# A change to a kernel

A Trainium2 kernel in raw Bass. Each change is traced through the code before it is run; then its result is given, and at the end why.

## The inputs

From the reference program:

~~~python
D_MODEL = 1024
BATCH = 1
SEQ = 2048
DEPTH = 1
CHUNK = 64
HEAD_DIM = 64
EPS = 1e-6
A_HEADS = 8
A_KV_HEADS = 2
A_GROUP = A_HEADS // A_KV_HEADS
WINDOW = 128
WINDOW_CHUNKS = WINDOW // CHUNK
B_HEADS = 8
Q_RANK = 256
KV_RANK = 128
IDX_HEADS = 4
IDX_DIM = 64
TOPK_MAX = 256
B_QBLOCK = 128
D_MIX = A_HEADS * HEAD_DIM + B_HEADS * HEAD_DIM
D_FF = -(-8 * D_MODEL // (3 * 256)) * 256
IN_SIZES = (A_HEADS * HEAD_DIM,
            A_KV_HEADS * HEAD_DIM,
            A_KV_HEADS * HEAD_DIM,
            Q_RANK,
            KV_RANK,
            IDX_DIM,
            IDX_HEADS)
D_IN = sum(IN_SIZES)
kernel_name = "hymba_swa_sink_dsa_alibi_sandwich_adaln"
_drawn_inputs = setup_inputs
def setup_inputs(seed: int = 0) -> dict:
    key = jax.random.key(seed)
    ks = jax.random.split(key, 20)
    f32 = jnp.float32
    def nrm(k, shape, scale):
        return jax.random.normal(k, shape, f32) * scale
    def gain(k, n):
        return 1.0 + 0.05 * jax.random.normal(k, (DEPTH, n), f32)
    return {
        "x": jax.random.normal(ks[0], (BATCH, SEQ, D_MODEL), f32),
        "c": jax.random.normal(ks[1], (BATCH, D_MODEL), f32),
        "w_ada": nrm(ks[2], (DEPTH, D_MODEL, 6 * D_MODEL), 0.5 * D_MODEL ** -0.5),
        "b_ada": nrm(ks[3], (DEPTH, 6 * D_MODEL), 0.01),
        "g_pre_mix": gain(ks[4], D_MODEL),
        "g_post_mix": gain(ks[5], D_MODEL),
        "w_in": nrm(ks[6], (DEPTH, D_MODEL, D_IN), D_MODEL ** -0.5),
        "q_norm_g": gain(ks[7], Q_RANK),
        "kv_norm_g": gain(ks[8], KV_RANK),
        "w_uq": nrm(ks[9], (DEPTH, Q_RANK, B_HEADS * HEAD_DIM), Q_RANK ** -0.5),
        "w_qidx": nrm(ks[10], (DEPTH, Q_RANK, IDX_HEADS * IDX_DIM), Q_RANK ** -0.5),
        "w_ukv": nrm(ks[11], (DEPTH, KV_RANK, 2 * HEAD_DIM), KV_RANK ** -0.5),
        "a_sinks": nrm(ks[12], (DEPTH, A_HEADS), 0.5),
        "w_o": nrm(ks[13], (DEPTH, D_MIX, D_MODEL), D_MIX ** -0.5),
        "g_pre_ffn": gain(ks[14], D_MODEL),
        "g_post_ffn": gain(ks[15], D_MODEL),
        "w_gate_up": nrm(ks[16], (DEPTH, D_MODEL, 2 * D_FF), D_MODEL ** -0.5),
        "w_down": nrm(ks[17], (DEPTH, D_FF, D_MODEL), D_FF ** -0.5),
    }
def setup_inputs(seed=0):
    import zlib
    import numpy as np
    out = dict(_drawn_inputs(seed))
    spreads = {}
    factors = {'g_post_mix': 3.341,
     'kv_norm_g': 4.01,
     'a_sinks': 8.0,
     'g_pre_ffn': 3.076,
     'g_post_ffn': 3.94}
    for name, (base, spread) in spreads.items():
        noise = np.random.default_rng([zlib.crc32(name.encode()), seed]).standard_normal(out[name].shape)
        drawn = base * np.exp(spread * noise) if base else spread * noise
        out[name] = __import__('jax').numpy.asarray(drawn.astype(out[name].dtype))
    for name, factor in factors.items():
        out[name] = (out[name] * factor).astype(out[name].dtype)
    return out
~~~

## The kernel

This version passes the check below. Parts that the changes do not touch are left out, as marked.

~~~python
from contextlib import ExitStack
import concourse.bass as bass
from concourse import mybir
F32 = mybir.dt.float32
F32R = mybir.dt.float32r
BF16 = mybir.dt.bfloat16
F16 = mybir.dt.float16
I32 = mybir.dt.int32
ALU = mybir.AluOpType
ACT = mybir.ActivationFunctionType
AX = mybir.AxisListType
P = 128
D = 1024
T = 2048
KD = D // P
CHUNK = 64
HD = 64
HEADS = 8
A_KV = 2
Q_RANK = 256
KV_RANK = 128
IDX_HEADS = 4
TOPK = 256
# ... lines 24 to 26 left out
NB = T // P
# ... lines 28 to 31 left out
LOWEST = -3.0e38
C_KA, C_VA, C_CQ, C_CKV, C_KI, C_WI = 512, 640, 768, 1024, 1152, 1216
BANK = 512
# ... lines 35 to 38 left out
class Resident:
    def __init__(self, ctx, nc):
        def sb(name, shape):
            return ctx.enter_context(nc.sbuf_tensor(name, shape, F32))
# ... lines 43 to 47 left out
        self.w_uk2 = sb("w_uk2", [P, 2 * HD])
        self.w_uv = sb("w_uv", [P, HD])
# ... lines 50 to 53 left out
        self.weights_in = ctx.enter_context(nc.semaphore("weights_in"))
        self.w_in_loaded = ctx.enter_context(nc.semaphore("w_in_loaded"))
        self.x_loaded = ctx.enter_context(nc.semaphore("x_loaded"))
def modulation(nc, w, shared):
    with ExitStack() as ctx:
        def sb(name, shape, dt=F32):
            return ctx.enter_context(nc.sbuf_tensor(name, shape, dt))
        def sem(name):
            return ctx.enter_context(nc.semaphore(name))
        NCH = 2 * D // BANK
# ... lines 64 to 71 left out
        scale = sb("scale1", [P, D])
        ps = ctx.enter_context(nc.psum_tensor("mod_ps", [P, NCH, BANK], F32))
# ... lines 74 to 109 left out
        def _(dve):
# ... lines 111 to 122 left out
            for n in range(NCH):
                dve.wait_ge(prod, n + 1)
                at = slice((n % 2) * BANK, (n % 2 + 1) * BANK)
# ... lines 126 to 133 left out
        def _(pe):
            pe.wait_ge(wide, KD)
            for n in range(NCH):
                pe.wait_ge(wada_in[n], 16)
                for k in range(KD):
                    mm = nc.tensor.matmul(ps[:, n, :], cwide[:, k, :], wada[:, n, k, :],
# ... lines 140 to 154 stand in the diff
def mixing_steps():
    steps = ([("norm", 0), ("transposes", 0)] + [("proj", 0, c) for c in range(5)]
# ... lines 157 to 202 stand in the diff
LAG = {"scalar": {"mod": 0, "mod_rows": 1, "transposes": 0, "proj": 0, "latent": 1, "latent_up": 1, "queries": 1},
       "vector": {"norm": 1, "latent": 2, "latent_up": 2, "queries": 2}}
WORK_USES = {"mod": lambda s: 1, "mod_rows": lambda s: 1, "transposes": lambda s: 2, "proj": lambda s: (s[2] + 1) % 2, "latent": lambda s: 2,
             "latent_up": lambda s: 1, "queries": lambda s: 1,
             "scores": lambda s: IDX_HEADS * len(key_chunks("B", s[1]))}
SPLITS = {"latent": 2, "latent_up": 3, "queries": 2}
def engine_order(engine):
    steps, beside = mixing_steps()
# ... lines 211 to 231 left out
def key_chunks(kind, b):
    cols = P * len(key_tiles(kind, b))
    return [(o, min(BANK, cols - o)) for o in range(0, cols, BANK)]
class Plan:
    def __init__(self):
        self.steps = mixing_steps()[0]
        self.heads = [s[1:4] for s in self.steps if s[0] == "head"]
        self.head_no = {h: i for i, h in enumerate(self.heads)}
        self.chunk0, self.group0 = [], []
        m = t = 0
        for kind, b, h in self.heads:
# ... lines 243 to 265 left out
def mixing(nc, w, shared):
    plan = Plan()
    with ExitStack() as ctx:
        def sb(name, shape, dt=F32):
            return ctx.enter_context(nc.sbuf_tensor(name, shape, dt))
        def psum(name, shape):
            return ctx.enter_context(nc.psum_tensor(name, shape, F32))
        def sem(name):
            return ctx.enter_context(nc.semaphore(name))
        w_in, w_uq, w_qi, w_uk2, w_uv = shared.w_in, shared.w_uq, shared.w_qi, shared.w_uk2, shared.w_uv
        pre, gq, gkv, sink, x_in = shared.pre, shared.gq, shared.gkv, shared.sink, shared.x_in
        weights_in, x_loaded = shared.weights_in, shared.x_loaded
        ident = sb("ident", [P, P])
        neg_half = sb("neg_half", [P, 1])
        ndist = sb("ndist", [P, T], F16)
        bias_a = sb("bias_a", [P, 2 * P])
        bias_v = sb("bias_v", [P, 2 * P])
# ... lines 283 to 288 left out
        q_hi = {"A": sb("qa_hi", [P, HEADS, P], F32R), "B": sb("qb_hi", [P, HEADS, P], F32R)}
        q_lo = {"A": sb("qa_lo", [P, HEADS, P], F32R), "B": sb("qb_lo", [P, HEADS, P], F32R)}
        qi_hi = sb("qi_hi", [P, IDX_HEADS, P], F32R)
        qi_lo = sb("qi_lo", [P, IDX_HEADS, P], F32R)
        raw = sb("raw_heads", [P, 4, P])
        k_hi = sb("k_hi", [P, 3, P], F32R)
        h_T = sb("h_T", [P, KD, P])
# ... lines 296 to 315 stand in the diff
        exp_sink = sb("exp_sink", [P, 2, HEADS])
        negmax = sb("negmax", [P, 4])
        total = sb("total", [P, 2, HEADS])
# ... lines 319 to 321 left out
        ada = sb("ada", [P, KD, P])
        mod_cols = sb("mod_cols", [P, MOD_STEPS])
        mod_rows = sb("mod_rows", [MOD_STEPS, P])
# ... lines 325 to 330 stand in the diff
        obank = [psum("obank0", [P, BANK]), psum("obank1", [P, BANK])]
        ada_in = sem("ada_in")
        ada_used = sem("ada_used")
# ... lines 334 to 339 left out
        consts = sem("consts")
        x_ssq = sem("x_ssq")
# ... lines 342 to 352 left out
        relu_used = sem("relu_used")
# ... lines 354 to 356 left out
        exp_done = sem("exp_done")
        pt_full = sem("pt_full")
# ... lines 359 to 364 stand in the diff
        o_stored = sem("o_stored")
        dve_step = sem("dve_step")
        pool_step = sem("pool_step")
# ... lines 368 to 370 left out
        def bias_of(kind, b, o, n):
            if kind == "A":
                return bias_a[:, (P if b == 0 else 0) + o:][:, 0:n]
            if b < 2:
                return bias_v[:, 2 * P - P * (b + 1) + o:][:, 0:n]
            return bias_b[:, o:o + n]
        @block.sync
        def _(sp):
# ... lines 379 to 392 left out
            sp.dma_start(w["mods"].rearrange("r (n p) -> (r n) p", p=P), mod_rows[:]).then_inc(mod_stored, 16)
            sp.wait_ge(mod_stored, 16)
            sp.wait_ge(o_stored, 16 * 2 * NB)
        @block.gpsimd
        def _(pool):
            step = [0]
            def link(ins):
                step[0] += 1
                ins.then_inc(pool_step, 1)
                pool.wait_ge(pool_step, step[0])
# ... lines 403 to 411 stand in the diff
                nc.gpsimd.memset(mod_add, 0.0).then_inc(ada_filled, 1)
                pool.wait_ge(mod_copied, 1)
                pool.wait_ge(affine_in, 16 * AFFINE_LOADS)
                link(nc.gpsimd.tensor_tensor(mod_rows[:], mod_rows[:], mod_bias, ALU.add))
                link(nc.gpsimd.tensor_tensor(mod_rows[:], mod_rows[:], mod_gain, ALU.mult))
                nc.gpsimd.tensor_tensor(mod_rows[:], mod_rows[:], mod_add, ALU.add).then_inc(mod_made, 1)
            pool.wait_ge(weights_in, 16 * N_W)
            for s in plan.steps:
# ... lines 420 to 425 stand in the diff
                if s[0] == "norm":
                    done, out_ready, jobs = x_ssq, x_rstd, ((0, D),)
                else:
                    done, out_ready, jobs = lat_ssq, lat_rstd, ((1, Q_RANK), (2, KV_RANK))
                pool.wait_ge(done, b + 1)
# ... lines 431 to 433 left out
                for j, width in jobs:
                    ins = nc.gpsimd.tensor_tensor(rstd[:, j:j + 1], rstd[:, j:j + 1], neg_half[:], ALU.pow)
# ... lines 436 to 443 left out
        def _(pe):
# ... lines 445 to 473 left out
            def latent(s):
# ... lines 475 to 482 left out
                mm = nc.tensor.transpose(ps[:, 3 * P:4 * P], lat[:, Q_RANK:], ident[:])
                mm.then_inc(work_full, 1)
                ps = next_work(u + 1)
                for j in range(2):
                    mm = nc.tensor.transpose(ps[:, j * P:(j + 1) * P], lat[:, j * P:(j + 1) * P], ident[:])
                mm.then_inc(work_full, 1)
            def latent_up(s):
                b = s[1]
                u = plan.work0[s]
                pe.wait_ge(work_free, plan.work0["latent", b] + 2)
                ps = next_work(u)
# ... lines 494 to 502 stand in the diff
                u = plan.work0[s]
                ps = next_work(u)
                for n in range(4):
                    if kind == "A":
                        pe.wait_ge(work_free, plan.work0["proj", b, 0] + 1)
                        mm = nc.tensor.transpose(ps[:, n * P:(n + 1) * P], pj[:, n * P:(n + 1) * P], ident[:])
# ... lines 509 to 515 stand in the diff
                ps = next_work(plan.work0[s])
                pe.wait_ge(ada_in, 16 * (n + 1))
                for k in range(KD):
                    mm = nc.tensor.matmul(ps[:, 0:1], ada[:, k, :], shared.c_act[:, k:k + 1],
                                          start=(k == 0), stop=(k == KD - 1))
                mm.then_inc(work_full, 1)
            def turn_mod(s):
                u = plan.work0[s]
                ps = next_work(u)
                pe.wait_ge(work_free, plan.work0["mod", MOD_STEPS - 1] + 1)
                nc.tensor.transpose(ps[0:MOD_STEPS, 0:P], mod_cols[:], ident[:]).then_inc(work_full, 1)
            def scores(s):
# ... lines 528 to 537 left out
            def piece(i, c):
# ... lines 539 to 552 left out
                for at, width, keys in spans:
                    out = ps[:, at:at + width]
                    nc.tensor.matmul(out, q_hi[kind][:, h, :], keys, start=True, stop=False)
                    mm = nc.tensor.matmul(out, q_lo[kind][:, h, :], keys, start=False, stop=True)
                mm.then_inc(piece_full, 1)
            def transpose_group(i, g):
                tiles = plan.groups(i)[g]
                t = plan.group0[i] + g
                if g == 0:
                    pe.wait_ge(exp_done, i + 1)
                if t >= 2:
# ... lines 564 to 570 stand in the diff
                tiles = plan.groups(i)[g]
                last = g == len(plan.groups(i)) - 1
                t = plan.group0[i] + g
# ... lines 574 to 577 left out
                for j, kt in enumerate(tiles):
                    v = vb[:, kt, :] if kind == "B" else va[:, kt % 4, HD * (h // 4):HD * (h // 4 + 1)]
                    mm = nc.tensor.matmul(obank[o % 2][:, h * HD:(h + 1) * HD], probT[:, t % 2, j * P:(j + 1) * P], v,
# ... lines 581 to 592 left out
            def head(i):
                n = len(plan.heads)
                pieces = len(key_chunks(*plan.heads[i][0:2])) if i < n else 0
                groups = len(plan.groups(i - 2)) if 2 <= i < n + 2 else 0
                for c in range(max(pieces, groups, 1)):
                    if c < pieces:
                        piece(i, c)
                    if c < groups:
                        transpose_group(i - 2, c)
                    if c == 0 and 3 <= i < n + 3:
                        weighted_values(i - 3, len(plan.groups(i - 3)) - 1)
                    if 1 <= c < groups:
                        weighted_values(i - 2, c - 1)
                if i >= 4:
                    turn_output(i - 4)
# ... lines 608 to 611 left out
            for s in plan.steps:
# ... lines 613 to 628 left out
                elif s[0] == "head":
                    head(i)
                    i += 1
            for j in range(4):
# ... lines 633 to 638 stand in the diff
                return ap.rearrange("p (j t) -> p j t", t=P)
            def norm(s):
# ... lines 641 to 645 left out
                nc.scalar.activation(squares, x_in[:], ACT.Square, accum_out=ssq[:, 0:1]).then_inc(x_ssq, 1)
# ... lines 647 to 650 left out
            def mod(s):
# ... lines 652 to 659 left out
            def turn_mod(s):
# ... lines 661 to 672 left out
                nc.scalar.activation(mod_rows[:], work[u % 2][0:MOD_STEPS, 0:P], ACT.Copy).then_inc(mod_copied, 1)
                act.wait_ge(mod_copied, 1)
# ... lines 675 to 682 stand in the diff
            def proj(s):
                _, b, part = s
# ... lines 685 to 688 left out
                if c == 0:
                    if b:
                        act.wait_ge(lat_ready, 2 * b)
                        act.wait_ge(work_full, plan.work0["queries", "A", b - 1] + 1)
# ... lines 693 to 708 left out
            def latent(s):
# ... lines 710 to 715 left out
                if ("scores", b - 2) in plan.work0:
                    act.wait_ge(relu_used, plan.score0[b - 2] + IDX_HEADS * len(key_chunks("B", b - 2)))
# ... lines 718 to 721 left out
                ps = work[u % 2]
                keys = ps[:, 0:3 * P]
                nc.scalar.activation(ka[0:HD, :, b % 4, :], pairs(keys[0:HD, 0:2 * P]), ACT.Copy)
# ... lines 725 to 733 stand in the diff
                act.wait_ge(work_full, u + 1)
                ps = work[u % 2]
# ... lines 736 to 740 left out
                nc.scalar.activation(raw[:, 0:2, :], pairs(ps[:, 0:2 * P]), ACT.Copy).then_inc(raw_ready, 1)
# ... lines 742 to 747 left out
            def queries(s):
# ... lines 749 to 759 left out
                act.sem_inc(work_free, 1)
            def scores(s):
# ... lines 762 to 767 stand in the diff
                        if r >= 2:
                            act.wait_ge(relu_used, r - 1)
                        nc.scalar.activation(relu[:, r % 2, 0:n], work[u % 2][:, 0:n], ACT.Relu).then_inc(work_free, 1)
                        u += 1
                        r += 1
            def exponent(i):
# ... lines 774 to 788 stand in the diff
                for g, tiles in enumerate(plan.groups(i)):
                    if (g < 2) != first:
                        continue
                    t = plan.group0[i] + g
                    n = P * len(tiles)
                    act.wait_ge(pt_full, t + 1)
                    if t >= 2:
                        act.wait_ge(pv_done, t - 1)
                    nc.scalar.activation(probT[:, t % 2, 0:n], tbank[t % 2][:, 0:n], ACT.Copy).then_inc(pt_ready, 1)
            def copy_output(i):
# ... lines 799 to 801 left out
                o = OUT_ORDER.index((kind, b))
                act.wait_ge(o_turned, o + 1)
# ... lines 804 to 810 stand in the diff
                if 2 <= i < n + 2:
                    copy_transposed(i - 2, True)
                if 1 <= i <= n:
# ... lines 814 to 819 stand in the diff
            for s in engine_order("scalar"):
                if s[0] == "norm":
                    norm(s)
# ... lines 823 to 832 left out
                elif s[0] == "latent_up":
                    latent_up(s)
                elif s[0] == "queries":
                    queries(s)
# ... lines 837 to 843 stand in the diff
        @block.vector
        def _(dve):
            step = [0]
            def link(ins, between=None, third=3):
                step[0] += 1
                done = step[0]
                ins.then_inc(dve_step, 1)
                if between:
                    between(third)
                dve.wait_ge(dve_step, done)
            def norm(s):
# ... lines 855 to 879 left out
            def queries(s):
# ... lines 881 to 885 left out
            def scores(s):
# ... lines 887 to 889 left out
                for o, n in key_chunks("B", b):
                    for h in range(IDX_HEADS):
# ... lines 892 to 917 stand in the diff
                link(nc.vector.tensor_scalar(reject[:], count[:], float(TOPK), bit, ALU.is_lt, ALU.mult),
                     between, 2)
                link(nc.vector.scalar_tensor_tensor(cand[:], cand[:], following, reject[:],
# ... lines 921 to 934 stand in the diff
                    link(nc.vector.scalar_tensor_tensor(need[:], rank[:, L - 1:L], float(TOPK - L), count[:],
                                                        ALU.add, ALU.add))
# ... lines 937 to 940 left out
                if b > 2:
                    dve.wait_ge(piece_read, plan.last_piece("B", b - 1))
                nc.vector.scalar_tensor_tensor(bias_b[:, 0:L], above[:, 0:L], -BIG, ndist[:, T - L:],
                                               ALU.mult, ALU.add).then_inc(bias_ready, 1)
            def logits(i, c):
                kind, b, h = plan.heads[i]
# ... lines 947 to 954 stand in the diff
                    dve.wait_ge(piece_read, m)
# ... lines 956 to 962 stand in the diff
                kind, b, h = plan.heads[i]
                if h < HEADS - 1:
                    return
                o = OUT_ORDER.index((kind, b))
                dve.wait_ge(pv_done, plan.group0[i + 1])
# ... lines 968 to 973 left out
                nc.vector.tensor_tensor(o_norm[:], obank[o % 2][:].rearrange("p (h d) -> p h d", d=HD),
                                        rtotal[:].unsqueeze(2).to_broadcast([P, HEADS, HD]),
                                        ALU.mult).then_inc(o_scaled, 1)
            def own_work(i, pieces, begin, end):
                for part in range(begin, end):
                    if part < pieces:
# ... lines 980 to 989 stand in the diff
                    nonlocal done
# ... lines 991 to 1001 stand in the diff
            nc.vector.tensor_scalar(neg_sink[:], sink[:], -1.0, None, ALU.mult).then_inc(consts, 1)
            for h in range(HEADS):
# ... lines 1004 to 1014 stand in the diff
            nc.vector.memset(bias_v[0:CHUNK, 2 * P - CHUNK:], -BIG).then_inc(consts, 1)
            dve.wait_ge(shared.w_in_loaded, 16)
            for h in range(HEADS):
                mine = w_in[:, :, h * HD:(h + 1) * HD]
                nc.vector.tensor_scalar(mine, mine, 1.0 / SLOPES[h], None, ALU.mult).then_inc(scaled_in, 1)
            dve.wait_ge(consts, N_CONST)
            i = 0
            for s in engine_order("vector"):
# ... lines 1023 to 1028 left out
                elif s[0] == "latent_up":
                    latent_up(s)
                elif s[0] == "queries":
                    queries(s)
# ... lines 1033 to 1039 stand in the diff
def raw_counts():
    out, n = {}, 0
    for s in mixing_steps()[0]:
        n += s[0] in SPLITS
# ... lines 1044 to 1050 stand in the diff
    with ExitStack() as ctx:
        def sb(name, shape, dt=F32):
            return ctx.enter_context(nc.sbuf_tensor(name, shape, dt))
        def psum(name, shape):
            return ctx.enter_context(nc.psum_tensor(name, shape, F32))
        def sem(name):
            return ctx.enter_context(nc.semaphore(name))
# ... lines 1058 to 1069 left out
        ident = sb("ident2", [P, P])
# ... lines 1071 to 1074 left out
        tbank = [psum("turn0", [P, KD, P]), psum("turn1", [P, KD, P])]
        consts = sem("p_consts")
# ... lines 1077 to 1095 left out
        pool_step = sem("p_pool_step")
# ... lines 1097 to 1281 left out
        def sb(name, shape, dt=F32):
            return ctx.enter_context(nc.sbuf_tensor(name, shape, dt))
        def psum(name, shape):
            return ctx.enter_context(nc.psum_tensor(name, shape, F32))
        def sem(name):
            return ctx.enter_context(nc.semaphore(name))
# ... lines 1288 to 1328 left out
        pool_step = sem("f_pool_step")
# ... lines 1330 to 1601 left out
    w["mods"] = nc.dram_tensor("mods", (4, D), F32).ap()
# ... lines 1603 to 1613 left out
~~~

## The check

Each version is built for the chip and then run in the instruction-level simulator with its race detector on. The run must end, and the outputs must be finite and agree with the reference within bounds. A version can fail by a data race, a semaphore race, a deadlock, NaN or inf, wrong values, a read of memory that it has not written, or a refusal by the build. The simulator fills memory that was never written with NaN and refuses most reads of bytes that still belong to an earlier tile.

## Change 1, to the kernel above

~~~diff
--- before.py
+++ after.py
@@ -140,15 +140,38 @@
                                           start=(k == 0), stop=(k == KD - 1))
                 mm.then_inc(prod, 1)
 SEARCH = [("bit", j) for j in range(32)] + [("ties", 0), ("ties", 1)]
-BESIDE = (
-    (6, [2, 3, 3, 3, 2, 3, 3, 2], [2, 2, 2, 1, 1, 1, 2, 2]),
-    (15, [2, 2, 3, 2, 2, 3, 2, 2], [2, 2, 2, 2, 2, 2, 2, 2]),
-)
-def beside_heads(b):
-    for last_tile, a, b_heads in BESIDE:
-        if b <= last_tile:
-            assert sum(a) + sum(b_heads) == len(SEARCH)
-            return a, b_heads
+ON_SCALAR = [("bit", j) for j in range(32)]
+AFTER_SCALAR = [("above", 0), ("ties", 0), ("ties", 1)]
+def searched_by_scalar(b):
+    return b % 2 == 1
+def slot_weight(kind, b):
+    return 3.0 if kind == "A" else 2.5 + 0.45 * (b + 1)
+def spread(weights, n):
+    whole, at, out = sum(weights), 0.0, []
+    for wt in weights:
+        first = round(n * at / whole)
+        at += wt
+        out.append(range(first, round(n * at / whole)))
+    return out
+def search_slots(b):
+    slots = []
+    for it in (b - 2, b - 1):
+        if it + 2 < NB:
+            slots += [(it, "A", h) for h in range(HEADS)]
+        slots += [(it, "B", h) for h in range(HEADS)]
+    vector, scalar = {}, {}
+    if searched_by_scalar(b):
+        wts = [slot_weight(kind, it) for it, kind, h in slots[:-2]]
+        for slot, r in zip(slots, spread(wts, len(ON_SCALAR))):
+            scalar[slot] = [(b, ON_SCALAR[n]) for n in r]
+        vector[slots[-2]] = [(b, AFTER_SCALAR[0]), (b, AFTER_SCALAR[1])]
+        vector[slots[-1]] = [(b, AFTER_SCALAR[2])]
+    else:
+        wts = [slot_weight(kind, it) for it, kind, h in slots[:-1]]
+        for slot, r in zip(slots, spread(wts, len(SEARCH) - 1)):
+            vector[slot] = [(b, SEARCH[n]) for n in r]
+        vector[slots[-1]] = [(b, SEARCH[-1])]
+    return vector, scalar
 MOD_STEPS = 4 * D // P
 MOD_GAINS = ("g_post_mix", None, "g_pre_ffn", "g_post_ffn")
 GT1, SH2, SC2, GT2 = range(4)
@@ -157,46 +180,56 @@
              + [("queries", "A", 0), ("gains", 0), ("latent", 0), ("latent_up", 0), ("norm", 1)])
     beside = set()
     mods = 0
+    vector, scalar = {}, {}
+    for b in range(NB):
+        if P * (b + 1) > TOPK:
+            for all_of, mine in zip((vector, scalar), search_slots(b)):
+                for slot, actions in mine.items():
+                    all_of.setdefault(slot, []).extend(actions)
     def add(*side):
         steps.extend(side)
         beside.update(side)
     def front_a(b, h):
         add(*{0: [("transposes", b)], 2: [("proj", b, 0)], 3: [("proj", b, 1)], 4: [("proj", b, 2)],
               5: [("proj", b, 3)], 6: [("proj", b, 4)]}.get(h, []))
-    for h in range(HEADS):
-        steps.append(("head", "A", 0, h, None, range(0)))
-        front_a(1, h)
-    steps += [("queries", "A", 1), ("gains", 1), ("latent", 1), ("latent_up", 1), ("norm", 2)]
+    def modulate():
+        nonlocal mods
+        if mods < MOD_STEPS:
+            add(("mod", mods))
+            mods += 1
+    for b in range(2):
+        for h in range(HEADS):
+            steps.append(("head", "A", b, h, (), ()))
+            front_a(b + 1, h)
+            if b and h in (1, 7):
+                modulate()
+        steps += [("queries", "A", b + 1), ("gains", b + 1), ("latent", b + 1), ("latent_up", b + 1),
+                  ("norm", b + 2)]
     for b in range(NB):
-        nxt = b + 1 if b + 1 < NB else None
-        chosen = nxt if nxt and P * (nxt + 1) > TOPK else None
-        done = 0
-        beside_a, beside_b = beside_heads(b)
-        if chosen:
-            steps.append(("scores", chosen))
-        if not nxt:
+        nxt = b + 2 if b + 2 < NB else None
+        if nxt:
+            steps.append(("scores", nxt))
+        else:
             steps.append(("queries", "B", b))
         for h in range(HEADS if nxt else 0):
-            steps.append(("head", "A", nxt, h, chosen, range(done, done + beside_a[h])))
-            done += beside_a[h]
-            if b + 2 < NB:
-                front_a(b + 2, h)
+            at = (b, "A", h)
+            steps.append(("head", "A", nxt, h, tuple(vector.get(at, ())), tuple(scalar.get(at, ()))))
+            if b + 3 < NB:
+                front_a(b + 3, h)
             if h == 3:
                 add(("queries", "B", b))
-            if h in (1, 7) and mods < MOD_STEPS:
-                add(("mod", mods))
-                mods += 1
+            if h in (1, 7):
+                modulate()
         for h in range(HEADS):
-            steps.append(("head", "B", b, h, chosen, range(done, done + beside_b[h])))
-            done += beside_b[h]
-            if b + 2 < NB:
-                add(*{0: [("queries", "A", b + 2), ("gains", b + 2)], 2: [("latent", b + 2)],
-                      4: [("latent_up", b + 2)]}.get(h, []))
-            if b + 3 < NB and h == 6:
-                add(("norm", b + 3))
+            at = (b, "B", h)
+            steps.append(("head", "B", b, h, tuple(vector.get(at, ())), tuple(scalar.get(at, ()))))
+            if b + 3 < NB:
+                add(*{0: [("queries", "A", b + 3), ("gains", b + 3)], 2: [("latent", b + 3)],
+                      4: [("latent_up", b + 3)]}.get(h, []))
+            if b + 4 < NB and h == 6:
+                add(("norm", b + 4))
             if h == 5 and b < 4:
-                add(("mod", mods))
-                mods += 1
+                modulate()
             if b == NB - 2 and h == 1:
                 add(("mod_rows",))
     return steps, beside
@@ -296,20 +329,27 @@
         pj = sb("pj", [P, D_IN])
         kk = sb("kk", [P, 3, 2, HD])
         lat = sb("lat", [P, Q_RANK + KV_RANK])
-        latT = sb("latT", [P, 2, 3, P])
+        latT = sb("latT", [P, 3, 3, P])
         widx = sb("widx", [P, 2, IDX_HEADS])
         ssq = sb("ssq", [P, 3])
         rstd = sb("rstd", [P, 3])
         relu = sb("relu", [P, 2, BANK])
-        score = sb("score", [P, T])
+        score = sb("score", [P, 2, T])
         above = sb("above", [P, T], BF16)
         rank = sb("rank", [P, T], F16)
         cand = sb("cand", [P, 1], I32)
         reject = sb("reject", [P, 1], I32)
         count = sb("count", [P, 1])
         need = sb("need", [P, 1])
-        logit = sb("logit", [P, 2, T])
-        prob = sb("prob", [P, 2, T])
+        less_more = sb("less_more", [P, 1])
+        pick = sb("pick", [P, 1], I32)
+        pick_next = sb("pick_next", [P, 1], I32)
+        pick_back = sb("pick_back", [P, 1], I32)
+        power = sb("power", [P, 31])
+        toward = sb("toward", [P, 31])
+        toward_int = sb("toward_int", [P, 31], I32)
+        positive = sb("positive", [P, 1])
+        logit = sb("logit", [P, 3, T])
         probT = sb("probT", [P, 2, BANK])
         mx = sb("mx", [P, 2, 4])
         neg_sink = sb("neg_sink", [P, HEADS])
@@ -325,6 +365,7 @@
         mod_bias, mod_gain, mod_add = (ada[0:MOD_STEPS, i, :] for i in range(3))
         squares = h_T[:].rearrange("p k t -> p (k t)")
         equal = squares.bitcast(BF16)
+        signs = relu[:].rearrange("p r n -> p (r n)").bitcast(BF16)
         work = [psum("work0", [P, BANK]), psum("work1", [P, BANK])]
         lbank = [psum("lbank0", [P, BANK]), psum("lbank1", [P, BANK])]
         tbank = [psum("tbank0", [P, BANK]), psum("tbank1", [P, BANK])]
@@ -359,6 +400,10 @@
         pt_ready = sem("pt_ready")
         pv_done = sem("pv_done")
         bias_ready = sem("bias_ready")
+        score_ready = sem("score_ready")
+        signs_summed = sem("signs_summed")
+        pick_ready = sem("pick_ready")
+        pick_counted = sem("pick_counted")
         o_scaled = sem("o_scaled")
         o_turned = sem("o_turned")
         o_copied = sem("o_copied")
@@ -403,9 +448,46 @@
             link(nc.gpsimd.memset(ident[:], 0.0))
             nc.gpsimd.affine_select(out=ident[:], in_=ident[:], compare_op=ALU.not_equal, fill=1.0, base=0,
                                     pattern=[[-1, P]], channel_multiplier=1).then_inc(dist_made, 1)
-            nc.gpsimd.iota(score[:], [[-1, T]], base=T - P, channel_multiplier=1,
+            nc.gpsimd.iota(score[:, 0, :], [[-1, T]], base=T - P, channel_multiplier=1,
                            allow_small_or_imprecise_dtypes=True).then_inc(dist_made, 1)
             link(nc.gpsimd.memset(neg_half[:], -0.5))
+            for k in range(31):
+                nc.gpsimd.memset(power[:, k:k + 1], 2.0 ** k).then_inc(pool_step, 1)
+            step[0] += 31
+            pool.wait_ge(pool_step, step[0])
+            def start_pick(b):
+                if b > 3:
+                    pool.wait_ge(bias_ready, b - 3)
+                nc.gpsimd.memset(pick[:], 0).then_inc(pick_ready, 1)
+            def move_pick(b, action):
+                L = P * (b + 1)
+                nth = b // 2 - 1
+                if action[0] == "bit" and action[1] == 0:
+                    pool.wait_ge(signs_summed, 32 * nth + 1)
+                    link(nc.gpsimd.tensor_scalar(positive[:], less_more[:], float(L - 2 * TOPK), None, ALU.is_le))
+                    link(nc.gpsimd.tensor_scalar(pick_back[:], positive[:], -1.0, None, ALU.add))
+                    link(nc.gpsimd.tensor_scalar(positive[:], positive[:], 2.0, -1.0, ALU.mult, ALU.add))
+                    link(nc.gpsimd.tensor_scalar(toward[:], power[:], positive[:], None, ALU.mult))
+                    link(nc.gpsimd.tensor_scalar(toward_int[:], power[:], positive[:], None, ALU.mult))
+                    nc.gpsimd.tensor_tensor(pick[:], pick_back[:], toward_int[:, 30:31], ALU.add
+                                            ).then_inc(pick_ready, 1)
+                    pool.wait_ge(pick_ready, 34 * nth + 2)
+                    return
+                if action[0] == "bit":
+                    j = action[1]
+                    k = 31 - j
+                    link(nc.gpsimd.tensor_tensor(pick_next[:], pick[:], toward_int[:, max(k - 1, 0):max(k - 1, 0) + 1],
+                                                 ALU.add))
+                    pool.wait_ge(signs_summed, 32 * nth + j + 1)
+                    link(nc.gpsimd.tensor_scalar(pick_back[:], less_more[:], float(L - 2 * TOPK), toward[:, k:k + 1],
+                                                 ALU.is_gt, ALU.mult))
+                    nc.gpsimd.tensor_tensor(pick[:], pick_next[:], pick_back[:], ALU.subtract).then_inc(pick_ready, 1)
+                    pool.wait_ge(pick_ready, 34 * nth + j + 2)
+                    return
+                pool.wait_ge(pick_counted, nth + 1)
+                link(nc.gpsimd.tensor_scalar(pick_back[:], less_more[:], float(TOPK), positive[:],
+                                             ALU.is_lt, ALU.mult))
+                nc.gpsimd.tensor_tensor(pick[:], pick[:], pick_back[:], ALU.subtract).then_inc(pick_ready, 1)
             def modulate():
                 pool.wait_ge(ada_used, 1)
                 nc.gpsimd.memset(mod_gain, 1.0).then_inc(ada_filled, 1)
@@ -420,6 +502,11 @@
                 if s[0] == "mod_rows":
                     modulate()
                     continue
+                if s[0] == "scores" and searched_by_scalar(s[1]):
+                    start_pick(s[1])
+                if s[0] == "head":
+                    for b, action in s[5] + tuple(x for x in s[4] if x[1][0] == "above"):
+                        move_pick(b, action)
                 if s[0] not in ("norm", "gains"):
                     continue
                 b = s[1]
@@ -494,9 +581,9 @@
                 for n in range(2):
                     for k in range(2):
                         nc.tensor.matmul(ps[:, n * P:(n + 1) * P], w_qi[:, k, n * P:(n + 1) * P],
-                                         latT[:, b % 2, k, :], start=(k == 0), stop=(k == 1))
-                nc.tensor.matmul(ps[:, 2 * P:3 * P], w_uk2[:], latT[:, b % 2, 2, :], start=True, stop=True)
-                mm = nc.tensor.matmul(ps[:, 3 * P:3 * P + HD], latT[:, b % 2, 2, :], w_uv[:], start=True, stop=True)
+                                         latT[:, b % 3, k, :], start=(k == 0), stop=(k == 1))
+                nc.tensor.matmul(ps[:, 2 * P:3 * P], w_uk2[:], latT[:, b % 3, 2, :], start=True, stop=True)
+                mm = nc.tensor.matmul(ps[:, 3 * P:3 * P + HD], latT[:, b % 3, 2, :], w_uv[:], start=True, stop=True)
                 mm.then_inc(work_full, 1)
             def queries(s):
                 _, kind, b = s
@@ -509,7 +596,7 @@
                         continue
                     for k in range(2):
                         mm = nc.tensor.matmul(ps[:, n * P:(n + 1) * P], w_uq[:, k, n * P:(n + 1) * P],
-                                              latT[:, b % 2, k, :], start=(k == 0), stop=(k == 1))
+                                              latT[:, b % 3, k, :], start=(k == 0), stop=(k == 1))
                 mm.then_inc(work_full, 1)
             def mod(s):
                 n = s[1]
@@ -564,7 +651,7 @@
                     pe.wait_ge(pt_ready, t - 1)
                 for j in range(len(tiles)):
                     c = (4 * g + j) * P
-                    mm = nc.tensor.transpose(tbank[t % 2][:, j * P:(j + 1) * P], prob[:, i % 2, c:c + P], ident[:])
+                    mm = nc.tensor.transpose(tbank[t % 2][:, j * P:(j + 1) * P], logit[:, i % 3, c:c + P], ident[:])
                 mm.then_inc(pt_full, 1)
             def weighted_values(i, g):
                 kind, b, h = plan.heads[i]
@@ -633,6 +720,7 @@
                 head(i + j)
         @block.scalar
         def _(act):
+            relus, signs_made = [0], [0]
             def copy_out(out, src, scale=1.0):
                 nc.scalar.activation(out, src, ACT.Copy, scale=scale).then_inc(work_free, 1)
             def pairs(ap):
@@ -675,8 +763,8 @@
                 nc.scalar.sem_inc(work_free, 1)
             def transposes(s):
                 u = plan.work0[s]
-                if s[1] >= 4:
-                    act.wait_ge(bias_ready, s[1] - 3)
+                if s[1] >= 5:
+                    act.wait_ge(bias_ready, s[1] - 4)
                 for half in range(2):
                     act.wait_ge(work_full, u + half + 1)
                     copy_out(h_T[:, 4 * half:4 * half + 4, :], pairs(work[(u + half) % 2][:]))
@@ -725,9 +813,9 @@
                 nc.scalar.activation(ki[0:HD, b * P:(b + 1) * P], keys[0:HD, 2 * P:], ACT.Copy)
                 nc.scalar.activation(k_hi[HD:P, 0:3, :], pairs(keys[HD:P, :]), ACT.Copy)
                 nc.scalar.activation(raw[HD:P, 0:3, :], pairs(keys[HD:P, :]), ACT.Copy).then_inc(raw_ready, 1)
-                copy_out(latT[:, b % 2, 2, :], ps[:, 3 * P:4 * P])
+                copy_out(latT[:, b % 3, 2, :], ps[:, 3 * P:4 * P])
                 act.wait_ge(work_full, u + 2)
-                copy_out(latT[:, b % 2, 0:2, :], pairs(work[(u + 1) % 2][:, 0:2 * P]))
+                copy_out(latT[:, b % 3, 0:2, :], pairs(work[(u + 1) % 2][:, 0:2 * P]))
             def latent_up(s):
                 b = s[1]
                 u = plan.work0[s]
@@ -762,6 +850,9 @@
                 b = s[1]
                 u = plan.work0[s]
                 r = plan.score0[b]
+                relus[0] = r + IDX_HEADS * len(key_chunks("B", b))
+                if signs_made[0]:
+                    act.wait_ge(signs_summed, signs_made[0])
                 for o, n in key_chunks("B", b):
                     for h in range(IDX_HEADS):
                         act.wait_ge(work_full, u + 1)
@@ -774,15 +865,13 @@
                 kind, b, h = plan.heads[i]
                 n = P * len(key_tiles(kind, b))
                 act.wait_ge(piece_read, plan.chunk0[i + 1])
-                if i >= 2:
-                    act.wait_ge(pt_full, plan.group0[i - 1])
                 o = OUT_ORDER.index((kind, b))
                 if h == 0 and o >= 2:
                     act.wait_ge(o_scaled, o - 1)
                 if kind == "A":
                     nc.scalar.activation(exp_sink[:, o % 2, h:h + 1], sink[:, h:h + 1], ACT.Exp,
                                          bias=negmax[:, i % 4:i % 4 + 1])
-                nc.scalar.activation(prob[:, i % 2, 0:n], logit[:, i % 2, 0:n], ACT.Exp, scale=-1.0,
+                nc.scalar.activation(logit[:, i % 3, 0:n], logit[:, i % 3, 0:n], ACT.Exp, scale=-1.0,
                                      bias=negmax[:, i % 4:i % 4 + 1],
                                      accum_out=total[:, o % 2, h:h + 1]).then_inc(exp_done, 1)
             def copy_transposed(i, first):
@@ -804,7 +893,18 @@
                 if o:
                     act.wait_ge(o_stored, 16 * o)
                 nc.scalar.activation(oT[:], pairs(obank[o % 2][:]), ACT.Copy).then_inc(o_copied, 1)
-            def head(i):
+            def sum_signs(b, action):
+                L = P * (b + 1)
+                j = action[1]
+                nth = b // 2 - 1
+                if j == 0:
+                    act.wait_ge(score_ready, b - 1)
+                act.wait_ge(relu_used, relus[0])
+                act.wait_ge(pick_ready, 34 * nth + j + 1)
+                nc.scalar.activation(signs[:, 0:L], score[:, b % 2, 0:L], ACT.Sign, scale=-1.0,
+                                     bias=pick[:].bitcast(F32), accum_out=less_more[:]).then_inc(signs_summed, 1)
+                signs_made[0] = 32 * nth + j + 1
+            def head(i, actions=()):
                 n = len(plan.heads)
                 if i >= 5:
                     copy_output(i - 5)
@@ -814,6 +914,8 @@
                     exponent(i - 1)
                 if 2 <= i < n + 2:
                     copy_transposed(i - 2, False)
+                for b, action in actions:
+                    sum_signs(b, action)
             act.wait_ge(weights_in, 16 * N_W)
             i = 0
             load_ada(0)
@@ -837,7 +939,7 @@
                 elif s[0] == "scores":
                     scores(s)
                 elif s[0] == "head":
-                    head(i)
+                    head(i, s[5])
                     i += 1
             for j in range(5):
                 head(i + j)
@@ -892,26 +994,38 @@
                         dve.wait_ge(work_free, u + 1)
                         wh = widx[:, b % 2, h:h + 1]
                         if h == 0:
-                            ins = nc.vector.tensor_scalar(score[:, o:o + n], relu[:, r % 2, 0:n], wh, None, ALU.mult)
+                            ins = nc.vector.tensor_scalar(score[:, b % 2, o:o + n], relu[:, r % 2, 0:n], wh, None, ALU.mult)
                         else:
-                            ins = nc.vector.scalar_tensor_tensor(score[:, o:o + n], relu[:, r % 2, 0:n], wh,
-                                                                 score[:, o:o + n], ALU.mult, ALU.add)
+                            ins = nc.vector.scalar_tensor_tensor(score[:, b % 2, o:o + n], relu[:, r % 2, 0:n], wh,
+                                                                 score[:, b % 2, o:o + n], ALU.mult, ALU.add)
                         ins.then_inc(relu_used, 1)
                         r += 1
                         u += 1
                         dve.wait_ge(relu_used, r)
                 L = P * (b + 1)
-                link(nc.vector.memset(score[0:CHUNK, L - CHUNK:L], LOWEST))
-                link(nc.vector.memset(cand[:], 0))
+                nc.vector.memset(score[0:CHUNK, b % 2, L - CHUNK:L], LOWEST).then_inc(score_ready, 1)
+                dve.wait_ge(score_ready, b - 1)
+                if not searched_by_scalar(b):
+                    link(nc.vector.memset(cand[:], 0))
             def search(b, action, between):
                 if action[0] == "bit":
                     threshold_bit(b, action[1], between)
+                elif action[0] == "above":
+                    count_next(b, between)
                 else:
                     ties(b, action[1])
                     between(3)
+            def count_next(b, between):
+                L = P * (b + 1)
+                nth = b // 2 - 1
+                dve.wait_ge(pick_ready, 34 * nth + 33)
+                nc.vector.tensor_scalar(above[:, 0:L], score[:, b % 2, 0:L], pick[:].bitcast(F32), None,
+                                        ALU.is_ge, ALU.add, accum_out=less_more[:]).then_inc(pick_counted, 1)
+                dve.wait_ge(pick_counted, nth + 1)
+                between(3)
             def threshold_bit(b, j, between):
                 L = P * (b + 1)
-                link(nc.vector.tensor_scalar(above[:, 0:L], score[:, 0:L], cand[:].bitcast(F32), None,
+                link(nc.vector.tensor_scalar(above[:, 0:L], score[:, b % 2, 0:L], cand[:].bitcast(F32), None,
                                              ALU.is_ge, ALU.add, accum_out=count[:]), between, 1)
                 bit = -1.0 if j == 0 else 2.0 ** (31 - j)
                 following = 0 if j == 31 else 1 << (30 - j)
@@ -921,14 +1035,16 @@
                                                     ALU.bitwise_xor, ALU.bitwise_xor), between)
             def ties(b, part):
                 L = P * (b + 1)
-                thr = cand[:].bitcast(F32)
+                thr = (pick if searched_by_scalar(b) else cand)[:].bitcast(F32)
                 if part == 0:
-                    if b + 2 < NB:
-                        dve.wait_ge(x_ssq, b + 3)
+                    if searched_by_scalar(b):
+                        dve.wait_ge(pick_ready, 34 * (b // 2))
+                    if b + 3 < NB:
+                        dve.wait_ge(x_ssq, b + 4)
                     else:
                         dve.wait_ge(lat_ssq, NB)
-                    nc.vector.tensor_scalar(equal[:, 0:L], score[:, 0:L], thr, None, ALU.is_equal)
-                    link(nc.vector.tensor_scalar(above[:, 0:L], score[:, 0:L], thr, None,
+                    nc.vector.tensor_scalar(equal[:, 0:L], score[:, b % 2, 0:L], thr, None, ALU.is_equal)
+                    link(nc.vector.tensor_scalar(above[:, 0:L], score[:, b % 2, 0:L], thr, None,
                                                  ALU.is_lt, ALU.add, accum_out=count[:]))
                     link(nc.vector.tensor_tensor_scan(rank[:, 0:L], equal[:, 0:L], equal[:, 0:L], 0.0,
                                                       ALU.add, ALU.max))
@@ -947,8 +1063,8 @@
                 pieces = len(key_chunks(kind, b))
                 o, n = key_chunks(kind, b)[c]
                 m = plan.chunk0[i] + c
-                if c == 0 and i >= 2:
-                    dve.wait_ge(exp_done, i - 1)
+                if c == 0 and i >= 3:
+                    dve.wait_ge(pt_full, plan.group0[i - 2])
                 if c == 0 and h == 0 and kind == "B" and b >= 2:
                     dve.wait_ge(bias_ready, b - 1)
                 if c:
@@ -956,7 +1072,7 @@
                 dve.wait_ge(piece_full, m + 1)
                 least = mx[:, i % 2, c - 1:c] if c else neg_sink[:, h:h + 1] if kind == "A" else -LOWEST
                 into = negmax[:, i % 4:i % 4 + 1] if c == pieces - 1 else mx[:, i % 2, c:c + 1]
-                nc.vector.tensor_tensor_reduce(logit[:, i % 2, o:o + n], lbank[m % 2][:, 0:n], bias_of(kind, b, o, n),
+                nc.vector.tensor_tensor_reduce(logit[:, i % 3, o:o + n], lbank[m % 2][:, 0:n], bias_of(kind, b, o, n),
                                                scale=-SLOPES[h], scalar=least, op0=ALU.add, op1=ALU.min,
                                                accum_out=into).then_inc(piece_read, 1)
             def scale_output(i):
@@ -980,10 +1096,10 @@
                         logits(i, part)
                     elif i >= 3:
                         scale_output(i - 3)
-            def head(i, kind, b, h, chosen, actions):
+            def head(i, kind, b, h, actions):
                 pieces = len(key_chunks(kind, b))
-                last = [] if not chosen or actions[-1] < len(SEARCH) - 1 else [actions[-1]]
-                actions = actions[0:len(actions) - len(last)] if chosen else []
+                last = [x for x in actions if x[1] == ("ties", 1)]
+                actions = [x for x in actions if x[1] != ("ties", 1)]
                 parts = pieces + 1
                 done = 0
                 def between(third):
@@ -991,11 +1107,11 @@
                     upto = parts * (3 * k + third) // (3 * len(actions))
                     own_work(i, pieces, done, upto)
                     done = upto
-                for k, n in enumerate(actions):
-                    search(chosen, SEARCH[n], between)
+                for k, (n, action) in enumerate(actions):
+                    search(n, action, between)
                 own_work(i, pieces, done, parts)
-                for n in last:
-                    search(chosen, SEARCH[n], lambda third: None)
+                for n, action in last:
+                    search(n, action, lambda third: None)
             dve.wait_ge(weights_in, 16 * N_W)
             for t in (*q_lo.values(), qi_lo):
                 nc.vector.memset(t[HD:P, :, :].bitcast(F32), 0.0).then_inc(consts, 1)
@@ -1004,11 +1120,12 @@
                 mine = w_uq[:, :, h * HD:(h + 1) * HD]
                 nc.vector.tensor_scalar(mine, mine, 1.0 / SLOPES[h], None, ALU.mult).then_inc(scaled_in, 1)
             dve.wait_ge(dist_made, 2)
-            link(nc.vector.tensor_scalar(logit[:, 0, 0:T], score[:], -1.0, None, ALU.mult))
-            link(nc.vector.tensor_tensor(score[:], score[:], logit[:, 0, 0:T], ALU.min))
-            nc.vector.tensor_copy(ndist[:], score[:]).then_inc(consts, 1)
-            link(nc.vector.tensor_copy(bias_a[:], score[:, T - 2 * P:]))
-            link(nc.vector.tensor_copy(bias_v[:], score[:, T - 2 * P:]))
+            dist = score[:, 0, :]
+            link(nc.vector.tensor_scalar(logit[:, 0, 0:T], dist, -1.0, None, ALU.mult))
+            link(nc.vector.tensor_tensor(dist, dist, logit[:, 0, 0:T], ALU.min))
+            nc.vector.tensor_copy(ndist[:], dist).then_inc(consts, 1)
+            link(nc.vector.tensor_copy(bias_a[:], dist[:, T - 2 * P:]))
+            link(nc.vector.tensor_copy(bias_v[:], dist[:, T - 2 * P:]))
             nc.vector.memset(bias_a[CHUNK:P, 0:P], -BIG).then_inc(consts, 1)
             nc.vector.memset(bias_a[0:CHUNK, 0:CHUNK], -BIG).then_inc(consts, 1)
             nc.vector.memset(bias_a[0:CHUNK, 2 * P - CHUNK:], -BIG).then_inc(consts, 1)
@@ -1033,7 +1150,7 @@
                 elif s[0] == "scores":
                     scores(s)
                 elif s[0] == "head":
-                    head(i, *s[1:])
+                    head(i, *s[1:5])
                     i += 1
             for j in range(3):
                 scale_output(i + j - 3)
@@ -1044,7 +1161,7 @@
         out[s] = n
     return out
 RAW_COUNT = raw_counts()
-OUT_ORDER = [("A", 0)] + [o for b in range(NB) for o in (("A", b + 1), ("B", b)) if o[1] < NB]
+OUT_ORDER = [("A", 0), ("A", 1)] + [o for b in range(NB) for o in (("A", b + 2), ("B", b)) if o[1] < NB]
 AFFINE_LOADS = 2 + sum(g is not None for g in MOD_GAINS)
 N_CONST = 9
 def project_output(nc, w):
~~~

### Trace

1. Diff, in order.
 - Schedule: `BESIDE` goes. `search_slots` spreads the search of b over iterations b-2 and b-1, with odd b on scalar and even b on vector. `mixing_steps` runs A two blocks ahead, with `scores` at nxt = b+2.
 - Buffers: `latT` ring 3, `score` [P,2,T], `logit` [P,3,T], `prob` gone. New small tiles: `less_more`, `pick*`, `power`, `toward*`, `positive`. `signs` is a bf16 view of `relu`.
 - Semaphores: `score_ready`, `signs_summed`, `pick_ready`, `pick_counted`.
 - Pool: `start_pick`, `move_pick`. PE: `latT` b%3, transposes from `logit` i%3. ACT: `sum_signs`, in-place Exp, wait on `bias_ready` s[1]-4.
 - DVE: `count_next`, `score` b%2, changed waits in `ties` and `logits`, and `head` with merged actions. `OUT_ORDER` changes.

2. Space. `score` adds 8 KiB per partition, `logit` adds 8 KiB and `prob` frees 16 KiB. `latT` adds 1.5 KiB and the small tiles add under 1 KiB. The total cannot be formed, and growth is about 2 KiB. `signs` needs L = 2048 bf16 = 4096 B, and `relu` is 2*512*4 = 4096 B. It fits.

3. Does `logit` i%3 get overwritten early? `logits(i,0)` waits `pt_full` ≥ `group0[i-2]`, so every group of heads up to i-3 is transposed, and head i-3 used the same slot. ACT's in-place Exp waits `piece_read` ≥ `chunk0[i+1]`, and PE waits `exp_done` ≥ i+1. The dropped ACT wait on `pt_full` guarded `prob`, which no longer exists. Closed by the `pt_full` wait.

4. `pick_ready` arithmetic for b=3, nth=0. The memset gives 1, bit 0 gives 2 (wait 34*0+2), bit 31 gives 33, and the final correction gives 34. ACT waits j+1, `count_next` waits 33, and `ties` waits 34*(3//2) = 34. For b=5 the memset gives 35 and ACT waits 34+0+1 = 35. `start_pick(5)` waits `bias_ready` ≥ 2, after blocks 2 and 3, so `pick` is no longer read for b=3. The counts agree.

5. Pick values. A nonnegative start is 0+2^30. A negative one is -1-2^30 = 0xBFFFFFFF, and adding negative powers moves that float toward zero, so the greedy test has the right direction. `power` column 30 holds exactly 2^30. The pool adds use int32 inputs and outputs, which the Trainium skill (GPSIMD Engine Reference) calls exact and wrapping. For `ALU.subtract` on int32 the Trainium skill does not say. That stays a small residual risk of wrong values.

6. `relu` shared as `signs`. `sum_signs` waits `relu_used` ≥ `relus[0]`, so DVE has read the last scores. The next `scores` waits `signs_summed` before writing `relu`. Successive sign sums are chained through Pool's `pick_ready`. Both directions are ordered.

7. Can `ties(b,0)` waiting `x_ssq` ≥ b+4 deadlock? norm(b+3) follows head (b-1,"B",6) on ACT, and DVE waits inside that head. PE may need `piece(i,2)` before group 2 of head i-2, and that needs DVE to have read piece 0. For b=12 the last spread slot starts at weight 155.0 of 162.9: round(31.4) = 31, so the slot holds bit 31 and ties 0, and bit 31 runs own work of 4*3//6 = 2 parts first. For b=11, "above" runs at least one part first. PE passes and ACT reaches norm. No cycle appears in the printed lines; `engine_order` is partly left out.

8. Rings. `latT`: latent(b+3) in iteration b follows `("queries","B",b)` at A head 3, so slot b%3 is free. `score`: block b+2 is written at iteration b, after search b ended in iteration b-1. `OUT_ORDER` A0, A1, A2, B0, A3, B1 matches the steps. These hold.

9. `above` and `count` have one copy each, yet two searches now overlap on DVE. Which vector actions fall in head (2,"B",7)? For b=3, `search_slots(3)` has 32 slots, so (2,"B",6) gets `("above",0),("ties",0)` and (2,"B",7) gets `("ties",1)`. For b=4 the slots start at (2,"A",0), so (2,"B",7) is index 15. Weights: 8*3.0 = 24, then 8*(2.5+0.45*3) = 30.8, then 24, then 7*4.3 = 30.1, total 108.9. Before index 15 the weight is 50.95, giving round(15.44) = 15. After it, 54.8 gives round(16.61) = 17. So b=4's bits 15 and 16 fall in that head.

10. The loop over b appends, so the list is `[(3,ties 1),(4,bit 15),(4,bit 16)]`. DVE `head` takes `last = [x for x in actions if x[1] == ("ties", 1)]` and runs the others first. Each `threshold_bit(4,…)` executes `tensor_scalar(above[:, 0:L], score[:, b % 2, 0:L], cand…, ALU.is_ge…, accum_out=count[:])` with L=640, over all 512 columns of block 3's mask. Index 14 starts at weight 47.1, round(14.27) = 14, and ends at 15, so bit 14 also runs in (2,"B",6) after `ties(3,0)`.

11. Does `ties(3,1)` still need the old `above`? Part 0 wrote `above` = score < thr. The end of `ties` writes `bias_b` from `above[:, 0:L], -BIG, ndist`. Could the left-out lines 937 to 940 rebuild the comparison? They are unchanged, while every access to `score` had to gain an index, as the diff shows; lines still using `score[:, 0:L]` would no longer select L columns. A merge with `rank`, `need` or `equal` cannot restore the less-than mask, wherever it sits. The suspicion stands: the mask of block 3 becomes block 4's `score >= cand`, of opposite sense, which masks high scorers and admits low ones.

12. Would it be reported as a race instead? Bits, `ties 0` and `ties 1` are all on DVE, and each of their writes of `above` passes through `link`, which waits `dve_step`. Accesses are ordered and the contents are wrong. Every score is written, so no NaN arises; the min-based shift keeps Exp finite.

13. The same overlap occurs for other odd blocks. For b=11, the search of 12 has slot weight 7.45 of 162.9, about 1.5 bits per B slot. Blocks 3, 5, …, 13 are hit; block 15 has no successor. Even blocks escape: odd searches put nothing on DVE before their final two slots.

14. Weighing: space, semaphore counts, rings and the relu alias close; the int32 subtract is unstated. The overwrite of `above` between `ties 0` and `ties 1` is certain on every schedule and spoils the sparse mask of six blocks of 128 rows, future columns included. The forecast is a run that ends with finite but wrong outputs.

Verdict before the run: it gives wrong values (chance of passing: 5 in 100).

### Result

The version deadlocked.

~~~text
DeadlockException: Deadlock detected!
simulate(): machine quiescent with 44 timeline(s) still parked — deadlock:
  core 0 I-13981: parked on SemWait { wait: SyncWait { sync_type: semaphore, id: 146, ant_name: Some("pick_ready"), wait_mode: sem_ge_imm, wait_value: Some(230), wait_reg: None }, receive_overhead_ns: 8 }
  core 0 I-18012: parked on SemWait { wait: SyncWait { sync_type: semaphore, id: 136, ant_name: Some("piece_full"), wait_mode: sem_ge_imm, wait_value: Some(399), wait_reg: None }, receive_overhead_ns: 7 }
  core 0 I-2119: parked on SemWait { wait: SyncWait { sync_type: semaphore, id: 118, ant_name: Some("mod_copied"), wait_mode: sem_ge_imm, wait_value: Some(1), wait_reg: None }, receive_overhead_ns: 8 }
  core 0 I-248: parked on SemWait { wait: SyncWait { sync_type: semaphore, id: 150, ant_name: Some("o_copied"), wait_mode: sem_ge_imm, wait_value: Some(30), wait_reg: None }, receive_overhead_ns: 0 }
  core 0 I-9058: parked on SemWait { wait: SyncWait { sync_type: semaphore, id: 141, ant_name: Some("pt_ready"), wait_mode: sem_ge_imm, wait_value: Some(389), wait_reg: None }, receive_overhead_ns: 29 }
[cut]
~~~

## Trying a fix

`pick_ready` 230 is 34*6+26: `sum_signs` of block 15, bit 25. Slot (14,"B",2) begins at weight 112.9 of 149.9 and ends at 122.15, so it holds bits 24 and 25. Pool never moves bit 24, because `modulate` blocks it at `mod_copied` 1, straight after (14,"B",1). Scalar's `mod_rows` lags by 1, likely behind the head holding those bits. `pt_ready` (PE), `piece_full` (DVE) and `o_copied` (sync) follow; the list is cut. The added head actions close this cycle. Pool must fill `ada` early and finish `mod_rows` after the last pick; that also suits either issuer of the unprinted affine loads, where only removing the lag might not. Separately, steps 9 to 11 found `above` overwritten between the two ties: both must run together, after the next block's bits.

~~~diff
--- before.py
+++ after.py
@@ -165,6 +165,6 @@
         for slot, r in zip(slots, spread(wts, len(ON_SCALAR))):
             scalar[slot] = [(b, ON_SCALAR[n]) for n in r]
-        vector[slots[-2]] = [(b, AFTER_SCALAR[0]), (b, AFTER_SCALAR[1])]
-        vector[slots[-1]] = [(b, AFTER_SCALAR[2])]
+        vector[slots[-2]] = [(b, AFTER_SCALAR[0])]
+        vector[slots[-1]] = [(b, AFTER_SCALAR[1]), (b, AFTER_SCALAR[2])]
     else:
         wts = [slot_weight(kind, it) for it, kind, h in slots[:-1]]
@@ -493,4 +493,5 @@
                 nc.gpsimd.memset(mod_gain, 1.0).then_inc(ada_filled, 1)
                 nc.gpsimd.memset(mod_add, 0.0).then_inc(ada_filled, 1)
+            def finish_modulation():
                 pool.wait_ge(mod_copied, 1)
                 pool.wait_ge(affine_in, 16 * AFFINE_LOADS)
@@ -508,4 +509,6 @@
                     for b, action in s[5] + tuple(x for x in s[4] if x[1][0] == "above"):
                         move_pick(b, action)
+                    if s[1:4] == ("B", NB - 1, 0):
+                        finish_modulation()
                 if s[0] not in ("norm", "gains"):
                     continue
@@ -1099,6 +1102,6 @@
             def head(i, kind, b, h, actions):
                 pieces = len(key_chunks(kind, b))
-                last = [x for x in actions if x[1] == ("ties", 1)]
-                actions = [x for x in actions if x[1] != ("ties", 1)]
+                last = [x for x in actions if x[1][0] == "ties"]
+                actions = [x for x in actions if x[1][0] != "ties"]
                 parts = pieces + 1
                 done = 0
~~~

Pool now signals `ada_filled` and goes on to block 15's picks; `mod_copied` is awaited only at head ("B",15,0), when no pick remains. Ties 0 and 1 become adjacent, after own work, so no bit separates their uses of `above`, and the `x_ssq` wait comes no earlier. No buffer or semaphore count changes. Remaining risks are the left-out affine and ties lines and the Pool integer arithmetic, whose values the deadlock hid. Passing is the likelier outcome. Chance of passing: 77 in 100.

The patched version passed the check.

The run confirms that the deadlock is gone and that the outputs agree; the patched version was not run on a chip. It cures the cycle by splitting `modulate`, and gives up finishing `mod_rows` before head ("B",15,0). Putting both ties after `own_work` also ends the interleaving of `("ties", 0)` with logits, for even blocks too. The try's "Ties 0 and 1 become adjacent" holds for odd blocks only: for even blocks `("ties", 0)` stays in `slots[-2]` and `("ties", 1)` in `slots[-1]`, and no bit falls between them because the next block's bits run on scalar. No run tested the ties hunks alone. Where the affine loads are issued remains a guess.

## Why change 1 failed

The decisive rule comes from the code: Pool runs `plan.steps` in order, so a wait placed between two picks must not depend on a scalar step that comes after a head needing the second pick. A chip would hang too: the Trainium skill's hang page names unsatisfiable semaphore waits as a cause. The kernel before the change was protected because its search ran on vector alone, with no Pool step per bit.

The trace in hindsight. The trace did not visit Pool's `if s[0] == "mod_rows": modulate()`. Step 4's counts are right, but they do not show that Pool always reaches the next `move_pick`. Listing Pool's other waits between `move_pick` calls, and placing `mod_rows` at `b == NB - 2 and h == 1` against `LAG`'s 1, would have pointed to the cycle. `engine_order` is partly left out; the parked waits on `pick_ready` 230 and `mod_copied` 1 confirm the order. Step 7 sought cycles only around `x_ssq`. Step 14's forecast of a run that ends is therefore false.

Steps 9 to 11 describe a separate fault whose numbers recount: bits 15 and 16 of block 4 write `above` before `ties(3,1)`. Its effect was not run alone, and that the left-out lines of `ties` do not rebuild the mask is inferred. The patched version does not have it: for odd blocks both ties actions sit in `slots[-1]`, and vector's `head` runs every ties action after the bits and after `own_work`.

To carry over. When a change makes one engine wait on another at every step of a loop, list every other wait the helper engine meets between those steps, and check that its supplier does not come later in the waiting engine's own lagged order.
